# Two-layer encoder: three token mixers and a gated feed-forward block

A Trainium2 kernel in Tile, and a series of changes to it. Each change is traced through the code, then its result is given.

For each layer, `mixers` projects the normalised tokens, runs state-space pairs (`ssd_pair`), a Fourier-filtered convolution (`hymix`) and an S5 branch with `glu`, and merges the three through tanh gates; `ffn_up` and `ffn_down` follow. Weights stream from HBM into `raw` and are either used whole or split into a high and a low part, so that TensorE forms products in three partial sums. ScalarE and VectorE evacuate PSUM tiles of the tags `mm`, `ax` and `p5` into SBUF tags such as `fm` and `fw`. The strings in `FO` give the code order of the mixer steps, and with it the order in which the tiles of each tag are first written. Data dependencies and slot releases order everything else, and `tc.high_priority` only decides which ready instruction goes first.

## The inputs

The reference program's inputs, by name, type and shape:

~~~text
x: float32 [1, 256, 1024]
norm_mix: float32 [2, 1024]
w_in: float32 [2, 1024, 7712]
hy_short_w: float32 [2, 3, 1536]
hy_short_b: float32 [2, 1536]
hy_w1: float32 [2, 33, 64]
hy_b1: float32 [2, 64]
hy_freq: float32 [2, 2, 64]
hy_w2: float32 [2, 64, 64]
hy_b2: float32 [2, 64]
hy_w3: float32 [2, 64, 1024]
hy_decay: float32 [2, 1024]
hy_bias: float32 [2, 512]
s5_a_re: float32 [2, 2, 32, 64]
s5_a_im: float32 [2, 2, 32, 64]
s5_log_dt: float32 [2, 2, 32]
s5_b_re: float32 [2, 2, 32, 64, 16]
s5_b_im: float32 [2, 2, 32, 64, 16]
s5_c_re: float32 [2, 2, 32, 16, 64]
s5_c_im: float32 [2, 2, 32, 16, 64]
s5_d: float32 [2, 512]
s5_w_glu: float32 [2, 512, 512]
s5_b_glu: float32 [2, 512]
ssd_conv_w: float32 [2, 5, 1536]
ssd_conv_b: float32 [2, 1536]
ssd_a_log: float32 [2, 2, 16]
ssd_dt_bias: float32 [2, 2, 16]
ssd_d: float32 [2, 16]
ssd_norm: float32 [2, 1024]
p_a: float32 [2, 512, 1024]
p_b: float32 [2, 512, 1024]
p_c: float32 [2, 1024, 1024]
w_out: float32 [2, 1024, 1024]
norm_ffn: float32 [2, 1024]
ffn_up: float32 [2, 1024, 5632]
ffn_conv_w: float32 [2, 3, 5632]
ffn_conv_b: float32 [2, 5632]
ffn_down: float32 [2, 2816, 1024]
norm_final: float32 [1024]
~~~

## The kernel

This version passes the check below. Parts that the changes do not touch are left out, as marked.

~~~python
import math
from contextlib import ExitStack
import numpy as np
import concourse.bass as bass
import concourse.tile as tile
from concourse import mybir
from concourse._compat import with_exitstack
F32 = mybir.dt.float32
F32R = mybir.dt.float32r
I32 = mybir.dt.int32
AF = mybir.ActivationFunctionType
ALU = mybir.AluOpType
PSUM = bass.MemoryType.PSUM
DRAM = bass.MemoryType.DRAM
P = 128
L = 256
D = 1024
KD = 8
HT = 4
XT = 12
FT = 22
EPS = 1e-6
PV = {}
# ... lines 24 to 28 left out
NPV = _off
CO = {}
# ... lines 31 to 34 left out
NCO = _off
UNITS = {}
_off = 0
for _name, _n in (("xbc", 12), ("s5u", 4), ("hy", 12), ("z", 8), ("ga", 8), ("pa", 4), ("gc", 8), ("pc", 8),
                  ("glu", 2), ("gb", 8), ("pb", 4), ("wout", 8), ("up", 44), ("down", 22)):
    UNITS[_name] = _off
    _off += _n
NUNIT = _off
NFM = 33
RPRI = 20000
RU = 4
RF = 4
FO = ('xzzzzxeszbzeszezeseshbbbxxxxehsxhsexhefshhhhhhhhmkscaacdddddldvdvd', 'xezbzesbebzbxssexeqxxsxxhhhhehsfeszhxezsshhzhhhhmkdzadadlzdddvdvd')
GW = ((1, 'a', 0),)
TB = 1
TBO = 0
SPL = ((1, 'h', 10), (0, 'x', 10), (0, 'x', 11))
EG = 0
EM = 1
WARM = 0
PR = {'unit': 4000, 'split': 2000, 'hy_w': 1000, 'cv_w': 4000, 'ff_w': 4000, 'ssd': 1000, 'gen': 0, 'scaled': 2000, 'run': 20000}
SZ = ()
SX = (1,)
NRAW = 4
NHI = 3
NLO = 4
RSQRT = 1597463007.0
MAGIC = 12582912.0
TWO_PI = 2.0 * math.pi
PI_A = 6.28125
PI_B = 0.0019350051879882812
PI_C = TWO_PI - PI_A - PI_B
PI_F = 3.1415925
@with_exitstack
def encoder(ctx: ExitStack, tc: tile.TileContext, a: dict, out: bass.AP):
    nc = tc.nc
    NL = a["wts"].shape[0]
    pool = lambda name, bufs, **kw: ctx.enter_context(tc.tile_pool(name=name, bufs=bufs, **kw))
# ... lines 73 to 76 left out
    fw = pool("fw", 7)
    sb = pool("sb", 6)
    s5p = pool("s5p", 1)
    sp = pool("sp", 2)
    gp = pool("gp", 1)
    psm = pool("psm", 3, space=PSUM)
# ... lines 83 to 85 left out
    Q = {"S": nc.sync, "A": nc.scalar, "P": nc.gpsimd}
    KTQ, YQ, DKQ, UQ, WQ, RQ = (Q[c] for c in "PAPSSA")
    V, A, T, G = nc.vector, nc.scalar, nc.tensor, nc.gpsimd
    def fmt(name, dt=F32):
        return fm.tile([P, L], dt, tag="fm", name=name)
    def fwt(name, dt=F32):
        return fw.tile([P, 512], dt, tag="fw", name=name)
    def kdt(name):
        return sp.tile([P, 512], F32, tag="R", bufs=3, name=name)
    def sbt(name):
        return sb.tile([P, 512], F32, tag="sb", name=name)
    def s5t(name):
        return s5p.tile([P, L], F32, tag="s5t", bufs=7, name=name)
    def s5w(name):
        return s5p.tile([P, 512], F32, tag="s5w", bufs=5, name=name)
    def ax5(name):
        return ps5.tile([P, 512], F32, tag="p5", name=name)
    def aux(name):
        return psa.tile([P, 512], F32, tag="ax", name=name)
    def mmt(name):
        return psm.tile([P, 512], F32, tag="mm", name=name)
    TAGS = {"a": aux, "5": ax5, "m": mmt}
    def tt(o, x, y, op):
        V.tensor_tensor(out=o, in0=x, in1=y, op=op)
    def stt(o, x, s, y, op0, op1):
        V.scalar_tensor_tensor(out=o, in0=x, scalar=s, in1=y, op0=op0, op1=op1)
    def ts(o, x, s1, s2, op0, op1):
        V.tensor_scalar(out=o, in0=x, scalar1=s1, scalar2=s2, op0=op0, op1=op1)
    def act(o, x, f, **kw):
        A.activation(out=o, in_=x, func=f, **kw)
    MUL, ADD, SUB, MIN, MAX = ALU.mult, ALU.add, ALU.subtract, ALU.min, ALU.max
    cst = cp.tile([P, NCO], F32, name="cst")
    cc = lambda n, w: cst[:, CO[n]:CO[n] + w]
    ident, ones = cc("ident", 128), cc("ones", 128)
    triU, triL = cst[:, CO["tri"]:CO["tri"] + 128], cst[:, CO["tri"] + 128:CO["tri"] + 256]
    dft = cp.tile([P, 3, 512], F32, name="dft")
    pvt = cp.tile([P, NL * NPV], F32, name="pvt")
    xt = [[hp.tile([P, 512], F32, tag=f"xt{c}{hf}", name="xt") for hf in range(2)] for c in range(2)]
    nc.scalar.dma_start(out=cst, in_=a["consts"])
    if WARM:
        wz, wq = sbt("wz"), mmt("warm")
        V.memset(wz, 0.0)
        for _ in range(WARM):
            T.matmul(wq[:, 0:L], lhsT=wz[:, 0:P], rhs=wz[:, 0:L], start=True, stop=True)
    x0 = [fmt("xg") for m in range(KD)]
    for m in range(KD):
        (nc.sync if m % 2 == 0 else nc.scalar).dma_start(out=x0[m], in_=a["xT"][:, m])
    for c in range(2):
        for hf in range(2):
            nc.scalar.dma_start(out=xt[c][hf], in_=a["xtok"][c, :, hf * 512:(hf + 1) * 512])
    nc.scalar.dma_start(out=pvt, in_=a["pvec"])
    def pv(l, n, i):
        c = l * NPV + PV[n] + i
        return pvt[:, c:c + 1]
    def whole(l, u):
        raw = wp.tile([P, 1024], F32, tag="raw", bufs=NRAW, name="raw")
        WQ.dma_start(out=raw, in_=a["wts"][l, u])
        return raw
    def mac_whole(ps, w, acts):
        for k, x in enumerate(acts):
            T.matmul(ps, lhsT=w[:, k * P:(k + 1) * P], rhs=x, start=k == 0, stop=k == len(acts) - 1)
    def unit(l, u):
        raw = whole(l, u)
        hi = wp.tile([P, 1024], F32R, tag="whi", bufs=NHI, name="whi")
        lo = wp.tile([P, 1024], F32R, tag="wlo", bufs=NLO, name="wlo")
        with tc.high_priority(offset=PR["unit"]):
            A.copy(out=hi, in_=raw)
            tt(lo, raw, hi.bitcast(F32), SUB)
        return hi, lo
    def mac(ps, w, ks, acts, first=True, last=True):
        hi, lo = w
        n = len(ks)
        for i, (k, (xh, xl_)) in enumerate(zip(ks, acts)):
            wh = hi[:, k * P:(k + 1) * P]
            T.matmul(ps, lhsT=wh, rhs=xh, start=first and i == 0, stop=False)
            T.matmul(ps, lhsT=wh, rhs=xl_, start=False, stop=False)
        for i, (k, (xh, xl_)) in enumerate(zip(ks, acts)):
            T.matmul(ps, lhsT=lo[:, k * P:(k + 1) * P], rhs=xh, start=False, stop=last and i == n - 1)
    def mac_tok(ps, w, ks, acts, first, last, apart=False):
        hi, lo = w
        n = len(ks)
        for cs in (((0,), (1,)) if apart else ((0, 1),)):
# ... lines 168 to 172 left out
            for i, k in enumerate(ks):
                for c in cs:
                    T.matmul(ps[c], lhsT=acts[k][0][:, c * P:(c + 1) * P], rhs=lo[:, i * 512:(i + 1) * 512],
                             start=False, stop=last and i == n - 1)
    def tok_half(l, u0, hf, acts, ps):
        n = len(acts) // 2
        for j in range(n):
            mac_tok(ps, unit(l, u0 + hf * n + j), (2 * j, 2 * j + 1), acts, j == 0, j == n - 1, j == n - 1)
    def raw_group(l, us, acts, tiles):
        ps = [t_[:, :L] for t_ in tiles]
        split_ = isinstance(acts[0], tuple)
# ... lines 184 to 192 left out
        return ps
    def scaled(ps, rsb, name):
        o = fmt(name)
        with tc.high_priority(offset=0):
            tt(o, ps, rsb, MUL)
        return o
    def split(src, name, scale=None, hi=None, lo=None):
        with tc.high_priority(offset=PR["split"]):
            return split_(src, name, scale, hi, lo)
    def split_(src, name, scale=None, hi=None, lo=None):
        hi = fmt(name + "h", F32R) if hi is None else hi
        lo = fmt(name + "l", F32R) if lo is None else lo
        if scale is None:
            A.copy(out=hi, in_=src)
            tt(lo, src, hi.bitcast(F32), SUB)
        else:
            act(hi, src, AF.Copy, scale=scale)
            stt(lo, src, scale, hi.bitcast(F32), MUL, SUB)
        return hi, lo
    def small(name, shape=(P, 32)):
        return sp.tile(list(shape), F32, tag="sm", bufs=22, name=name)
    def pair2(name):
        return sp.tile([P, 2], F32, tag="nm", bufs=6, name=name)
    def newton(ms):
        rs, t_ = pair2("rs"), pair2("rt")
        ri = rs.bitcast(I32)
        ts(ri, ms.bitcast(I32), 1, None, ALU.logical_shift_right, ALU.bypass)
        ts(ri, ri, -1.0, RSQRT, MUL, ADD)
        for _ in range(3):
            tt(t_, rs, rs, MUL)
            stt(t_, t_, -0.5, ms, MUL, MUL)
            stt(rs, t_, 1.5, rs, ADD, MUL)
        return rs
    def rows(rs):
        pb = aux("rb")
        for c in range(2):
            T.matmul(pb[:, c * P:(c + 1) * P], lhsT=rs[:, c:c + 1].broadcast_to([P, P]), rhs=ident,
                     start=True, stop=True)
        return pb[:, 0:L]
    class Rms:
        def __init__(self, n, scale):
            self.n, self.m, self.scale = n, 0, scale
        def add(self, t_):
            with tc.high_priority(offset=RPRI):
                sq = fmt("sq")
                act(sq, t_, AF.Square, scale=self.scale)
                k, n = self.m, self.n
                if k < n - 1:
                    if k == 0:
                        self.acc = sq
                    else:
                        tt(self.acc, self.acc, sq, ADD)
                    sq = self.acc
                if k == n - 2:
                    self.ps = aux("ssq")
                if k >= n - 2:
                    for c in range(2):
                        T.matmul(self.ps[:, c:c + 1], lhsT=sq[:, c * P:(c + 1) * P], rhs=ones[:, 0:1],
                                 start=k == n - 2 and c == 0, stop=k == n - 1 and c == 1)
            self.m += 1
        def end(self):
            ms = pair2("ms")
            ts(ms, self.ps[:, 0:2], 1.0 / (P * self.n), EPS, MUL, ADD)
            return newton(ms)
    class Norm:
        def __init__(self, g):
            self.g, self.ssq = g, sp.tile([P, 2, 2], F32, tag="ssq", bufs=2, name="ssq")
            self.xg, self.raw, self.tabs = [None] * KD, [None] * KD, None
            self.gen = []
        def gain(self, m):
            return cc("g0", 8)[:, m:m + 1] if self.g == (0, "norm_mix") else pv(*self.g, m)
        def square(self, c, hf):
            junk = fwt("junk")
            act(junk, xt[c][hf], AF.Square, accum_out=self.ssq[:, hf, c:c + 1])
        def tile_(self, n, t_, m):
            return hp.tile([P, L], F32 if n == "xg" else F32R, tag=f"{t_}{m}", name=n)
        def pair(self, m, src):
            mix = self.g[1] == "norm_mix"
            hi, lo = (self.tile_("xh", "hx", m), self.tile_("xo", "hl", m)) if mix else (fmt("xh", F32R), fmt("xo", F32R))
            self.raw[m] = (hi, lo)
            if src is None:
                x = self.xg[m] = x0[m]
                V.tensor_scalar_mul(x, x, self.gain(m))
# ... lines 276 to 280 left out
        def whole(self, m, src):
            x = self.xg[m] = fmt("xg") if self.g[1] == "norm_mix" else self.tile_("xg", "hx", m)
            act(x, src, AF.Copy, scale=self.gain(m))
        def cols(self):
            ms = pair2("ms")
            tt(ms, self.ssq[:, 0], self.ssq[:, 1], ADD)
            ts(ms, ms, 1.0 / D, EPS, MUL, ADD)
            return newton(ms)
    def residual(hf, ps, nm):
        with tc.high_priority(offset=RPRI):
            pt = [aux("xT") for _ in range(2)] if nm.g else None
            for c in range(2):
                x = xt[c][hf]
                tt(x, x, ps[c], ADD)
                if nm.g:
                    for i in range(4):
                        o = (i % 2) * L + c * P
                        T.transpose(pt[i // 2][:, o:o + P], x[:, i * P:(i + 1) * P], ident)
            for f in (nm.pair, nm.whole) if nm.g else ():
                for i in range(4):
                    f(4 * hf + i, pt[i // 2][:, (i % 2) * L:(i % 2 + 1) * L])
            for c in range(2):
                nm.square(c, hf)
    def norm(l, nm, dt=None):
        with tc.high_priority(offset=RPRI):
            rs = nm.cols()
            rb = rows(rs)
            rsb = sp.tile([P, L], F32, tag="rsb", bufs=1, name="rsb") if dt is not None else fmt("rsb")
            A.copy(out=rsb, in_=rb)
            res = []
            for m in range(KD):
                h = fmt("hn") if dt is None else hp.tile([P, L], F32, tag=f"hh{m}", name="hn")
                tt(h, nm.xg[m], rsb, MUL)
                if dt is not None:
                    q = m % 4
                    T.matmul(dt[0][32 * q:32 * q + 32, 0:L], lhsT=dt[1][:, m], rhs=h, start=m < 4, stop=m >= 4)
                    res.append(h)
                    continue
                hi = hp.tile([P, L], F32R, tag=f"hh{m}", name="hh")
                lo = hp.tile([P, L], F32R, tag=f"hl{m}", name="hl")
                A.copy(out=hi, in_=h)
                tt(lo, h, hi.bitcast(F32), SUB)
                res.append((hi, lo))
            rsh = sp.tile([P, 2], F32, tag="rsh", bufs=1, name="rsh")
            if dt is not None:
                V.tensor_scalar_mul(rsh, rs, 0.5)
            return res, rsb, rsh
    def proj(l, u, h, name, alt=None):
        ps = (alt or mmt)(name)[:, :L]
        if isinstance(h[0], tuple):
            mac(ps, unit(l, u), range(KD), h)
        else:
            mac_whole(ps, whole(l, u), h)
        return ps
    def conv(ps, l, wn, bn, i, taps, nt, name):
        with tc.high_priority(offset=PR[wn]):
            return conv_(ps, l, wn, bn, i, taps, nt, name)
# ... lines 338 to 360 left out
    h2 = cp.tile([P, L], F32, name="h2")
    def features():
        hyf = cp.tile([P, 4], F32, name="hyf")
        nc.scalar.dma_start(out=hyf, in_=a["hyf"])
        zw = fwt("zw")[0:33, 0:L + P]
        nc.scalar.dma_start(out=zw, in_=a["zw"])
        w2 = fmt("w2")[:, 0:64]
        nc.scalar.dma_start(out=w2, in_=a["hy_w2"])
        ps = aux("f1")
        T.matmul(ps[:, :L], lhsT=zw[:, L:L + P], rhs=zw[:, 0:L], start=True, stop=True)
        y1 = fmt("y1")
        ts(y1, ps[:, :L], hyf[:, 0:1], hyf[:, 1:2], ADD, MUL)
        h1 = fmt("h1")
        reduce_sin(h1, y1, [P, L], "f")
        ps = aux("f2")
        for l in range(NL):
            T.matmul(ps[64 * l:64 * l + 64, :L], lhsT=w2[64 * l:64 * l + 64, :], rhs=h1[64 * l:64 * l + 64, :],
                     start=True, stop=True)
        y2 = fmt("y2")
        ts(y2, ps[:, :L], hyf[:, 2:3], hyf[:, 3:4], ADD, MUL)
        reduce_sin(h2, y2, [P, L], "f")
        nc.scalar.dma_start(out=dft, in_=a["dft"])
    def filter_loads(l):
        res = []
        for d in range(2):
            cols = slice(d * 512, (d + 1) * 512)
            w3 = fwt("w3")
            nc.scalar.dma_start(out=w3[64 * l:64 * l + 64], in_=a["hy_w3"][64 * l:64 * l + 64, cols])
            dec = fwt("dec")
            nc.scalar.dma_start(out=dec, in_=a["hy_decay"][l:l + 1, cols].broadcast_to([P, 512]))
            res.append((w3, dec))
        return res
    def hyena_filter(l, loads):
        hk = [[None, None], [None, None]]
        for d in range(2):
            w3, dec = loads[d]
            act(dec, dec, AF.Abs)
            for t in range(2):
                ex = fwt("ex")
                act(ex, dec, AF.Exp, scale=cst[:, CO["negt"] + t:CO["negt"] + t + 1])
                ps = aux("f3")
                T.matmul(ps, lhsT=h2[64 * l:64 * l + 64, t * P:(t + 1) * P], rhs=w3[64 * l:64 * l + 64],
                         start=True, stop=True)
                tt(ex, ps, ex, MUL)
                hk[t][d] = ex
        V.memset(hk[0][1][0:1, :], 0.0)
        asum = None
        for t in range(2):
            for d in range(2):
                ab = fwt("ab")
                act(ab, hk[t][d], AF.Abs)
                if asum is None:
                    asum = ab
                else:
                    tt(asum, asum, ab, ADD)
        ps = aux("ksum")
        for m in range(HT):
            T.matmul(ps[:, m:m + 1], lhsT=asum[:, m * P:(m + 1) * P], rhs=ones[:, 0:1], start=True, stop=True)
        rn = sp.tile([P, HT], F32, tag="rn", name="rn")
        V.reciprocal(out=rn, in_=ps[:, 0:HT])
        hs = []
        for t in range(2):
            hd = fwt("hd")
            tt(hd, hk[t][0], hk[t][1], SUB)
            tt(hk[t][0], hk[t][0], hk[t][1], ADD)
            hs.append((hk[t][0], hd))
        V.memset(hs[0][1][0:1, :], 0.0)
        wf = cst[:, CO["wf"]:CO["wf"] + 1]
        dk = dp.tile([P, 5, 512], F32, tag="dk", bufs=2, name="dk")
        K, kn = {}, {"r0": 0, "s0": 1, "n0": 2, "r1": 3, "s1": 4}
        def save(key):
            DKQ.dma_start(out=dk[:, kn[key]], in_=K[key])
        for key, n, f, which in (("r0", 0, 0, 0), ("ny", 1, 0, 0), ("r1", 0, 1, 0), ("s0", 2, 0, 1), ("s1", 2, 1, 1)):
            ps = aux("kf")
            for t in range(2):
                T.matmul(ps, lhsT=dft[:, n, t * 256 + f * P:t * 256 + (f + 1) * P], rhs=hs[t][which],
                         start=t == 0, stop=t == 1)
            if key == "ny":
                act(K["n0"][0:1], ps[0:1], AF.Copy, scale=1.0 / 512)
                save("n0")
                continue
            K[key] = fwt("K" + key)
            act(K[key], ps, AF.Copy, scale=wf if f == 0 else 2.0 / 512)
            save(key)
            if key == "r0":
                K["n0"] = fwt("Kn0")
                act(K["n0"], ps, AF.Copy, scale=wf)
        return dk, rn
    NG = 32
    s5a = cp.tile([P, 3, NL, NG], F32, name="s5a")
    nc.scalar.dma_start(out=s5a, in_=a["s5a"])
    bbt = [cp.tile([P, 2, 4, 33], F32, name=f"bbt{i}") for i in range(2)]
    for t_ in bbt:
        V.memset(t_, 0.0)
    def cmul(o_r, o_i, xr, xi, yr, yi, t, n):
        t1, t2, t3, t4 = t
        tt(t1, xr, yr, MUL)
        tt(t2, xi, yi, MUL)
        tt(t3, xr, yi, MUL)
        tt(t4, xi, yr, MUL)
        tt(o_r, t1, t2, SUB)
        tt(o_i, t3, t4, ADD)
    def s5_tables(l):
# ... lines 464 to 506 left out
        def powers(name, src):
            o = sp.tile([P, 3, NG, 8], F32, tag=name, bufs=1, name=name)
# ... lines 509 to 518 left out
        rho = sp.tile([P, NG], F32, tag="rho", bufs=2, name="rho")
# ... lines 520 to 535 left out
        for b in range(4):
# ... lines 537 to 549 left out
            dph.append(dp.tile([P, 2, 8, 32], F32, tag=f"dph{b}", bufs=2, name="dph"))
            DKQ.dma_start(out=dph[b], in_=ph)
        return fj, zp, rho, dph
    def s5_gen(l, b, tabs):
        with tc.high_priority(offset=PR["gen"]):
            return s5_gen_(l, b, tabs)
    def s5_gen_(l, b, tabs):
# ... lines 557 to 561 left out
        bc = gp.tile([P, 4, 4, 16], F32, tag="bc", bufs=2, name="bc")
        nc.scalar.dma_start(out=bc, in_=a["s5bc"][l, b])
        bs = gp.tile([P, 2, 4, 16], F32, tag="bs", bufs=2, name="bs")
        tt(bs, bc[:, 0::2], bc[:, 1::2], ADD)
        dd = gp.tile([P, 16], F32, tag="dd", bufs=2, name="dd")
        nc.scalar.dma_start(out=dd, in_=a["s5dd"][l, b])
        Z = gp.tile([P, 2, 4, 9, 16], F32, tag="Z", bufs=2, name="Z")
# ... lines 569 to 618 left out
        drk = dp.tile([P, 144], F32, tag="drk", name="drk")
# ... lines 620 to 628 left out
        return pm, Z, kt, rt, ph
    def s5_run(l, b, gen, U, y):
        with tc.high_priority(offset=PR["run"]):
            return s5_run_(l, b, gen, U, y)
    def s5_run_(l, b, gen, U, y):
        pm, Z, kt, rt, ph = gen
        ps = ax5("S")
# ... lines 636 to 678 left out
    def gelu2(y):
        sq = s5t("gsq")
        act(sq, y, AF.Square, scale=math.sqrt(0.044715))
        stt(sq, sq, 1.0, y, ADD, MUL)
        act(sq, sq, AF.Tanh, scale=math.sqrt(2.0 / math.pi))
        stt(y, sq, 1.0, y, ADD, MUL)
        return y
    def mixers(l, nm):
        wdt = fmt("wdt").rearrange("p (k h) -> p k h", h=32)
        bcs = sp.tile([P, 2, 32], F32, tag="bcs", bufs=1, name="bcs")
# ... lines 689 to 698 left out
        xr = sp.tile([P, 2, 32], F32, tag="d_xr", bufs=1, name="xr")
# ... lines 700 to 702 left out
        U = sp.tile([P, NG, 34], F32, tag="U", bufs=1, name="U")
# ... lines 704 to 731 left out
        dh = sp.tile([P, 8], F32, tag="dh", bufs=2, name="dh")
        nh = sp.tile([P, 8], F32, tag="nh", bufs=2, name="nh")
        cd = l * NPV + PV["ssd_d"]
        cn = l * NPV + PV["ssd_norm"]
        V.tensor_scalar_mul(dh, pvt[:, cd:cd + 8], 1.0 if l in SX else 0.5)
        V.tensor_scalar_mul(nh, pvt[:, cn:cn + 8], 1.0 if l in SZ else 0.5)
        g2, X2, BC, hy, ya, yb, xk, flt, gc = [], [None] * 8, [None] * 4, {}, [], [], [], [], []
        S, q = {}, 1.0 if l in SX else 0.25
        merged = [[[None] * 2 for _ in range(2)] for _ in range(2)]
        gen, gp_, gq = list(nm.gen), [], []
        sm = lambda n, t_=None: sp.tile([P, 2, 32], F32, tag="d_" + (t_ or n), bufs=1, name=n)
        e, z_, z2, dt = (sm(n) for n in ("e", "z_", "z2", "dt"))
        act(e, xr, AF.Abs)
        act(e, e, AF.Exp, scale=-1.0)
        ts(z2, e, 2.0, None, ADD, ALU.bypass)
        V.reciprocal(out=z2, in_=z2)
        tt(z_, e, z2, MUL)
        tt(z2, z_, z_, MUL)
        q_ = sm("q_", "e")
        ts(q_, z2, 1.0 / 15, None, MUL, ALU.bypass)
        for k in (13, 11, 9, 7, 5, 3):
            stt(q_, q_, 1.0 / k, z2, ADD, MUL)
        stt(q_, q_, 1.0, z_, ADD, MUL)
        V.tensor_scalar_max(xr, xr, 0.0)
        stt(dt, q_, 2.0, xr, MUL, ADD)
        ea = small("ea")
        act(ea, bcs[:, 1], AF.Exp)
        av = sm("av", "z_")
        stt(av, dt, -1.0, ea.unsqueeze(1).broadcast_to([P, 2, 32]), MUL, MUL)
        pc = aux("cs")
        for c in range(2):
            T.matmul(pc[0:32, 256 * c:256 * c + 256], lhsT=av[:, c], rhs=cst[:, CO["tri"]:CO["tri"] + 256],
                     start=True, stop=True)
        csr = fwt("csr")[0:32].rearrange("p (c d x) -> p c d x", c=2, d=2)
        A.copy(out=csr, in_=pc[0:32].rearrange("p (c d x) -> p c d x", c=2, d=2))
        drc = dp.tile([2, 16, 2, P], F32, tag="drc", name="drc")
        for d in range(2):
            nc.scalar.dma_start(out=drc[d], in_=csr[16 * d:16 * d + 16, :, d])
        pt = aux("csT")
        for c in range(2):
            for d in range(2):
                T.transpose(pt[:, 32 * (2 * c + d):32 * (2 * c + d) + 32], csr[:, c, d], ident[0:32, 0:32])
        ptv = pt[:, 0:128].rearrange("p (c d h) -> p c d h", c=2, d=2)
        csn = sp.tile([P, 2, 2, 16], F32, tag="csn", bufs=1, name="csn")
        for d in range(2):
            act(csn[:, d], ptv[:, :, d, 16 * d:16 * d + 16], AF.Copy, scale=-1.0)
        ob = small("ob", (P, 2, 16))
        for c in range(2):
            T.matmul(pt[:, 128 + 16 * c:144 + 16 * c], lhsT=ones, rhs=av[:, c, 16 * c:16 * c + 16], start=True,
                     stop=True)
            tt(ob[:, c], pt[:, 128 + 16 * c:144 + 16 * c], csn[:, c, c], ADD)
        dsub = small("dsub", (P, 2, 16))
        tt(dsub, csn[:, 1], csn[:, 0], SUB)
        def mix(kind, i, u, name):
            if (l, kind, i) not in SPL:
                return proj(l, u, hs, name)
            ps = proj(l, u, nm.raw, name)
            o = fmt(name)
            with tc.high_priority(offset=PR["scaled"]):
                tt(o, ps, rsb, MUL)
            return o
        def z(m):
            ps = mix("z", m, UNITS["z"] + m, "z")
            th = fmt("thz")
            if l in SZ:
                act(th, ps, AF.Silu)
            else:
                act(th, ps, AF.Tanh, scale=0.5)
                stt(th, th, 1.0, ps, ADD, MUL)
            szs.append(th)
        def s5(b):
            if b % 2 == 0:
                g2.append(sp.tile([P, L], F32, tag="yb5", bufs=4, name="yb"))
            s5_run(l, b, gen[b], U, g2[-1])
            if b % 2:
                gelu2(g2[-1])
        def xbc(i):
            ps = mix("x", i, UNITS["xbc"] + i, "xbc")
            c = conv(ps, l, "cv_w", "cv_b", i, 5, XT, "cv")
            if l in SX:
                act(c, c, AF.Silu)
                return c
            th = fmt("th")
            act(th, c, AF.Tanh, scale=0.5)
            stt(c, th, 1.0, c, ADD, MUL)
            return c
        def scores():
            for g in range(2):
                Bt, Ct = BC[g], BC[2 + g]
                for c in range(2):
                    ps = aux("sc")
                    T.matmul(ps[:, :L], lhsT=Bt[:, c * P:(c + 1) * P], rhs=Ct, start=True, stop=True)
                    su = sp.tile([P, 3, P], F32, tag=f"su{g}{c}", bufs=1, name="su")
                    dg, of = ps[:, c * P:(c + 1) * P], ps[:, (1 - c) * P:(2 - c) * P]
                    stt(su[:, 0], dg, q, triU, MUL, MUL)
                    stt(su[:, 1], dg, q, triL, MUL, MUL)
                    act(su[:, 2], of, AF.Copy, scale=q)
                    S[g, c] = su
        def filt():
            if l == 0:
                features()
            flt.append(hyena_filter(l, loads or filter_loads(l)))
        def hyena(i):
            ps = mix("h", i, UNITS["hy"] + (i - 8 if i >= 8 else i if i >= 4 else i + 8), "hy")
            hy[i] = conv(ps, l, "hy_w", "hy_b", i, 3, XT, "hc")
        def hymix():
            dk, rn = flt[0]
            for m in range(HT):
                tt(hy[4 + m], hy[8 + m], hy[4 + m], MUL)
            sT = []
            for t in range(2):
                ps = aux("sT")
                for m in range(HT):
                    T.transpose(ps[:, m * P:(m + 1) * P], hy[4 + m][:, t * P:(t + 1) * P], ident)
                s_ = fwt("sTs")
                A.copy(out=s_, in_=ps)
                sT.append(s_)
            Y = {}
            for f in range(2):
                pr, pi = aux("Sr"), aux("Si")
                for n, ps in ((0, pr), (1, pi)):
                    for t in range(2):
                        o = t * 256 + f * P
                        T.matmul(ps, lhsT=dft[:, n, o:o + P], rhs=sT[t], start=t == 0, stop=t == 1)
                K = {}
                for k, key in enumerate(("r", "s", "n")[:3 - f]):
                    K[f"{key}{f}"] = kdt("K")
                    DKQ.dma_start(out=K[f"{key}{f}"], in_=dk[:, 3 * f + k])
                K.setdefault("n1", K.get("r1"))
                yr, yi, t1 = fwt("Yr"), fwt("Yi"), fwt("Yt")
                tt(yr, pr, K[f"r{f}"], MUL)
                tt(t1, pi, K[f"s{f}"], MUL)
                tt(yr, yr, t1, SUB)
                t1 = fwt("Yt")
                tt(yi, pr, K[f"s{f}"], MUL)
                tt(t1, pi, K[f"n{f}"], MUL)
                tt(yi, yi, t1, ADD)
                Y[f], Y[2 + f] = yr, yi
            for m in range(HT):
                ps = aux("yh")
                for f in range(4):
                    T.matmul(ps[:, :L], lhsT=Y[f][:, m * P:(m + 1) * P],
                             rhs=dft[:, 2 * (f // 2), (f % 2) * 256:(f % 2) * 256 + 256], start=f == 0, stop=f == 3)
                act(hy[4 + m], hy[4 + m], AF.Copy, scale=pv(l, "hy_bias", m))
                stt(hy[4 + m], ps[:, :L], rn[:, m:m + 1], hy[4 + m], MUL, ADD)
                tt(hy[4 + m], hy[4 + m], hy[m], MUL)
                ya.append(split(hy[4 + m], "ya"))
        def xkeys():
            for c in range(2):
# ... lines 881 to 888 left out
                xk.append(row)
        def gates(branch, hf):
            with tc.high_priority(offset=0):
                ps = [mmt("gt") for _ in range(2)]
                full = (l, branch, hf) in GW
                if full:
                    for j in range(4):
                        w = whole(l, UNITS["g" + branch] + 4 * hf + j)
                        for i in range(2):
                            for c in range(2):
                                T.matmul(ps[c], lhsT=h[2 * j + i][:, c * P:(c + 1) * P], rhs=w[:, i * 512:(i + 1) * 512],
                                         start=j == 0 and i == 0, stop=j == 3 and i == 1)
                else:
                    tok_half(l, UNITS["g" + branch], hf, nm.raw, ps)
                res = []
                for c in range(2):
                    res.append([fmt("thg") for _ in range(2)])
                    for q in range(2):
                        act(res[-1][q], ps[c][:, q * L:(q + 1) * L], AF.Tanh, scale=0.5 if full else rsh[:, c:c + 1])
                return res
        def merge(branch, acts, hf, th=None):
            th = th or gates(branch, hf)
            pp = [TAGS[t_]("pp") for t_ in {"a": "mm", "b": "mm", "c": ("mm", "55")[hf]}[branch]]
            tok_half(l, UNITS["p" + branch], hf, acts, pp)
            for c in range(2):
                for q in range(2):
                    t_ = th[c][q]
                    stt(t_, t_, 1.0, pp[c][:, q * L:(q + 1) * L], ADD, MUL)
                    if branch == "a":
                        merged[hf][c][q] = t_
                    elif branch == "c":
                        stt(merged[hf][c][q], t_, rs[:, c:c + 1], merged[hf][c][q], MUL, ADD)
                    else:
                        tt(merged[hf][c][q], merged[hf][c][q], t_, ADD)
        sp_ = lambda n: sb.tile([P, 512], F32R, tag="sb", name=n)
        s5r = lambda n: s5p.tile([P, 512], F32R, tag="s5w", bufs=5, name=n)
        yc, rms = [], []
        def ssd_pair(hp_):
            with tc.high_priority(offset=PR["ssd"]):
                ssd_pair_(hp_)
        def ssd_pair_(hp_):
            g = hp_ // 4
            py = aux("py")
            R, heads = [], (2 * hp_, 2 * hp_ + 1)
            for hd in heads:
                R.append(sp.tile([P, 512], F32, tag="R", bufs=3, name="R").rearrange("p (d c x) -> p d c x", d=2, c=2))
                RQ.dma_start(out=R[-1], in_=drc[:, hd:hd + 1].rearrange("d h c x -> h d c x").broadcast_to([P, 2, 2, P]))
            for c in range(2):
                Ms = []
                for hd, R_ in zip(heads, R):
                    M = sp.tile([P, L], F32, tag="M", bufs=3, name="M")
                    Ms.append(M)
                    dg, of = M[:, c * P:(c + 1) * P], M[:, (1 - c) * P:(2 - c) * P]
                    stt(dg, R_[:, 1, c], dsub[:, c, hd:hd + 1], R_[:, 0, c], ADD, MIN)
                    act(dg, dg, AF.Exp, bias=csn[:, 0, c, hd:hd + 1])
                    w_ = sp.tile([P, P], F32, tag="w_", bufs=3, name="w_")
                    act(w_, S[g, c][:, 1], AF.Copy, scale=dt[:, c, 16 + hd:17 + hd])
                    stt(w_, S[g, c][:, 0], dt[:, c, hd:hd + 1], w_, MUL, ADD)
                    tt(dg, w_, dg, MUL)
                    act(of, R_[:, c, 1 - c], AF.Exp, bias=ob[:, c, hd:hd + 1])
                    stt(of, of, dt[:, c, 16 * c + hd:16 * c + hd + 1], S[g, c][:, 2], MUL, MUL)
                for h2_, hd in enumerate(heads):
                    T.matmul(py[64 * h2_:64 * h2_ + 64, :L],
                             lhsT=xk[c][hd // 8][:, (hd % 8) * 64:(hd % 8) * 64 + 64], rhs=Ms[h2_],
                             start=c == 0, stop=c == 1)
            y = X2[hp_]
            stt(y, y, dh[:, hp_:hp_ + 1], py[:, :L], MUL, ADD)
            tt(y, y, szs[hp_], MUL)
            t_ = (sp_ if hp_ < 5 else s5r)("yc")
            yc.append(split(y, "yc", nh[:, hp_:hp_ + 1], t_[:, 0:L], t_[:, L:2 * L]))
            if hp_ == 0:
                rms.append(Rms(8, 1.0 if l in SZ else 0.5))
            rms[0].add(y)
        def glu():
            gg = [split(x, "gb", 0.5) for x in g2]
            bh = small("bh", (P, 4))
            cg = l * NPV + PV["b_glu"]
            V.tensor_scalar_mul(bh, pvt[:, cg:cg + 4], 0.5)
            for m in range(HT):
                if m % 2 == 0:
                    w = unit(l, UNITS["glu"] + m // 2)
                ps = mmt("glu")[:, :L]
                mac(ps, w, range(4 * (m % 2), 4 * (m % 2) + 4), gg)
                th = fmt("thb")
                act(th, ps, AF.Tanh, scale=0.5, bias=bh[:, m:m + 1])
                stt(th, th, 1.0, g2[m], ADD, MUL)
                yb.append(split(th, "yb", 0.25))
        fill = {
            "z": [lambda m=m: z(m) for m in range(8)],
            "b": [lambda m=m: BC.__setitem__(m, xbc(8 + m)) for m in range(4)] + [scores],
            "x": [lambda m=m: X2.__setitem__(m, xbc(m)) for m in range(8)],
            "k": [xkeys],
            "f": [filt],
            "h": [lambda i=i: hyena(i) for i in (8, 9, 10, 11, 4, 5, 6, 7, 0, 1, 2, 3)],
            "m": [hymix],
            "v": [lambda f=f: merge("b", yb, f, gq.pop(0) if gq else None) for f in range(2)],
            "a": [lambda f=f: merge("a", ya, f, gp_.pop(0) if gp_ else None) for f in range(2)],
            "p": [lambda f=f: gp_.append(gates("a", f)) for f in range(2)],
            "q": [lambda f=f: gq.append(gates("b", f)) for f in range(2)],
            "l": [glu],
            "c": [lambda f=f: gc.append(gates("c", f)) for f in range(2)],
            "e": [lambda b=b: gen.append(s5_gen(l, b, tabs)) for b in range(len(nm.gen), 8)],
        }
        fill["s"] = [lambda b=b: s5(b) for b in range(8)]
        fill["d"] = [lambda p_=p_: ssd_pair(p_) for p_ in range(8)]
        for t_ in FO[l]:
            fill[t_].pop(0)()
            if t_ == "b" and len(fill[t_]) == 1:
                fill[t_].pop(0)()
        assert not any(v for k_, v in fill.items() if k_ not in "cpq")
        while len(gc) < 2:
            gc.append(gates("c", len(gc)))
        rs = rms[0].end()
        mg = []
        def merged_pairs(ms):
            for m in ms:
                if m % 2 == 0:
                    ps = aux("mT")
                hf, q, r = m // 4, m // 2 % 2, m % 2
                for c in range(2):
                    T.transpose(ps[:, r * L + c * P:r * L + (c + 1) * P], merged[hf][c][q][:, r * P:(r + 1) * P], ident)
                mg.append(split(ps[:, r * L:(r + 1) * L], "mg", 0.5))
        nm = Norm((l, "norm_ffn"))
        merge("c", yc, 0, gc[0])
        if EM:
            merged_pairs(range(4))
        merge("c", yc, 1, gc[1])
        if not EM:
            merged_pairs(range(4))
        wo = [[mmt("wo"), mmt("wo")], [mmt("wo"), ax5("wo")]]
        for h_ in range(2):
            for hf in range(2):
                for j in (2 * h_, 2 * h_ + 1):
                    if (h_, hf, j) == (0, 1, 1):
                        merged_pairs(range(4, 8))
                    mac_tok(wo[hf], unit(l, UNITS["wout"] + 4 * hf + j), (2 * j, 2 * j + 1), mg, j == 0, j == 3, j == 3)
                if h_:
                    residual(hf, wo[hf], nm)
        return nm
    def ffn_up(l, nm):
        h, rsb, _ = norm(l, nm)
        acts = []
        wide = {}
        VAL = [TAGS[c] for c in "55a"]
        def hi_slot(m):
            if m < 4:
                return sp.tile([P, L], F32R, tag="yb5", bufs=4, name="ach")
            if m < 7:
                return sp.tile([P, L], F32R, tag="M", bufs=3, name="ach")
            if m < 13:
                k, n, tag, bufs, w = (m - 7) // 2, (m - 7) % 2, "R", 3, 512
            elif m < 17:
                k, n, tag, bufs, w = 9, m - 13, "U", 1, 1024
            else:
                return None
            if k not in wide:
                wide[k] = sp.tile([P, w], F32R, tag=tag, bufs=bufs, name="ach")
            return wide[k][:, n * L:(n + 1) * L]
        ups = raw_group(l, [UNITS["up"] + u for u in range(RF)], nm.raw, [(mmt, ax5)[u % 2]("up") for u in range(RF)])
        for m in range(FT):
            r = 2 * m < RF
            ps = scaled(ups[2 * m], rsb, "up") if r else proj(l, UNITS["up"] + 2 * m, h, "up")
            gt = conv(ps, l, "ff_w", "ff_b", m, 3, 2 * FT, "fg")
            act(gt, gt, AF.Silu)
            ps = scaled(ups[2 * m + 1], rsb, "up") if r else proj(l, UNITS["up"] + 2 * m + 1, h, "up", VAL[m % len(VAL)])
            vl = conv(ps, l, "ff_w", "ff_b", FT + m, 3, 2 * FT, "fv")
            tt(gt, gt, vl, MUL)
            acts.append(split(gt, "ac", hi=hi_slot(m)))
        return acts
    def ffn_down(l, acts):
        nm = Norm((l + 1, "norm_mix") if l + 1 < NL else None)
        if TB and nm.g:
            with tc.high_priority(offset=TBO):
                nm.tabs = s5_tables(l + 1)
                nm.gen = [s5_gen(l + 1, b, nm.tabs) for b in range(EG)]
        for hf in range(2):
            ps = [mmt("dn"), mmt("dn") if hf == 0 else ax5("dn")]
            tok_half(l, UNITS["down"], hf, acts, ps)
            residual(hf, ps, nm)
        return nm
    nm = Norm((0, "norm_mix"))
    with tc.high_priority(offset=RPRI):
        for m in range(KD):
            nm.pair(m, None)
# ... lines 1073 to 1075 left out
    for l in range(NL):
        nm = mixers(l, nm)
        acts = ffn_up(l, nm)
        nm = ffn_down(l, acts)
    with tc.high_priority(offset=RPRI):
        gf = [fwt("gf") for _ in range(2)]
        for hf in range(2):
            nc.scalar.dma_start(out=gf[hf], in_=a["nf"][:, hf * 512:(hf + 1) * 512].broadcast_to([P, 512]))
        os_ = {}
        for hf in range(2):
            for c in range(2):
                os_[hf, c] = fwt("o")
                (V if hf == 0 else G).tensor_tensor(out=os_[hf, c], in0=xt[c][hf], in1=gf[hf], op=MUL)
        rs = nm.cols()
        for (hf, c), o in os_.items():
            if hf == c:
                act(o, o, AF.Copy, scale=rs[:, c:c + 1])
            else:
                V.tensor_scalar_mul(o, o, rs[:, c:c + 1])
            (nc.scalar if hf == c else nc.sync).dma_start(out=out[c, :, hf * 512:(hf + 1) * 512], in_=o)
def _constants():
# ... lines 1097 to 1111 left out
    c = np.concatenate([np.eye(128), np.ones((128, 128)), tri, tri.T, negt, wf, sgn, np.tile(np.eye(32), (4, 1))], 1).astype(np.float32)
# ... lines 1113 to 1118 left out
def _pack(w):
    k, m = w.shape
    return w.reshape(k // P, P, m // P, P).transpose(2, 1, 0, 3)
def _rows(w):
    return w.reshape(-1, 2, P, 2, 512).transpose(3, 0, 2, 1, 4)
def _layout(i):
    NL = i["w_in"].shape[0]
# ... lines 1126 to 1140 left out
        def put(name, arr):
            arr = arr.reshape(-1, P, 1024)
            n = arr.shape[0]
            wts[l, UNITS[name]:UNITS[name] + n] = arr.reshape(n, P, 1024)
# ... lines 1145 to 1185 left out
def kernel(**inputs):
# ... lines 1187 to 1193 left out
    for name, v in ins.items():
        arrays[f"in_{name}_dram"] = v
        aps[name] = nc.dram_tensor(f"in_{name}_dram", v.shape, _mybir.dt.from_np(v.dtype), kind="ExternalInput").ap()
    o = nc.dram_tensor("out_0_dram", (2, P, D), F32, kind="ExternalOutput").ap()
# ... lines 1198 to 1203 left out
~~~

## The check

Each version is built for the chip and then run in the instruction-level simulator with its race detector on. The run must end, and the outputs must be finite and agree with the reference within bounds. A version can fail by a data race (a PSUM bank conflict among them), a semaphore race, a deadlock, NaN or inf, wrong values, a read of memory that it has not written, or a refusal by the build. The simulator fills memory that was never written with NaN and refuses most reads of bytes that still belong to an earlier tile. Tile gives a tile its slot at its first write; tiles of one tag take their slots in the order in which the code first writes them, while other ready work may be reordered; a deadlock over slots is found when the kernel is built.

## Change 1, to the kernel above

~~~diff
--- before.py
+++ after.py
@@ -44,15 +44,15 @@
 RPRI = 20000
 RU = 4
 RF = 4
-FO = ('xzzzzxeszbzeszezeseshbbbxxxxehsxhsexhefshhhhhhhhmkscaacdddddldvdvd', 'xezbzesbebzbxssexeqxxsxxhhhhehsfeszhxezsshhzhhhhmkdzadadlzdddvdvd')
+FO = ('xzzzzxehszzezeszbesebsbbxxxxehsxhsexhefshshhhhhhhmkcaacdddddldvdvd', 'xezbzesbebzsbsxeexqxxsxxhxhhhehsfzeszhezsshhhhhhmkdzdzadadldvdddv')
 GW = ((1, 'a', 0),)
+SPL = ()
+WARM = 0
+EG = 0
+EM = 0
 TB = 1
 TBO = 0
-SPL = ((1, 'h', 10), (0, 'x', 10), (0, 'x', 11))
-EG = 0
-EM = 1
-WARM = 0
-PR = {'unit': 4000, 'split': 2000, 'hy_w': 1000, 'cv_w': 4000, 'ff_w': 4000, 'ssd': 1000, 'gen': 0, 'scaled': 2000, 'run': 20000}
+PR = {'unit': 4000, 'split': 8000, 'hy_w': 8000, 'cv_w': 4000, 'ff_w': 4000, 'ssd': 1000, 'gen': 0, 'scaled': 2000, 'run': 20000}
 SZ = ()
 SX = (1,)
 NRAW = 4
@@ -231,7 +231,7 @@
         return pb[:, 0:L]
     class Rms:
         def __init__(self, n, scale):
-            self.n, self.m, self.scale = n, 0, scale
+            self.ps, self.n, self.m, self.scale = aux("ssq"), n, 0, scale
         def add(self, t_):
             with tc.high_priority(offset=RPRI):
                 sq = fmt("sq")
@@ -243,8 +243,6 @@
                     else:
                         tt(self.acc, self.acc, sq, ADD)
                     sq = self.acc
-                if k == n - 2:
-                    self.ps = aux("ssq")
                 if k >= n - 2:
                     for c in range(2):
                         T.matmul(self.ps[:, c:c + 1], lhsT=sq[:, c * P:(c + 1) * P], rhs=ones[:, 0:1],
@@ -253,7 +251,7 @@
         def end(self):
             ms = pair2("ms")
             ts(ms, self.ps[:, 0:2], 1.0 / (P * self.n), EPS, MUL, ADD)
-            return newton(ms)
+            return rows(newton(ms))
     class Norm:
         def __init__(self, g):
             self.g, self.ssq = g, sp.tile([P, 2, 2], F32, tag="ssq", bufs=2, name="ssq")
@@ -916,13 +914,8 @@
                     stt(t_, t_, 1.0, pp[c][:, q * L:(q + 1) * L], ADD, MUL)
                     if branch == "a":
                         merged[hf][c][q] = t_
-                    elif branch == "c":
-                        stt(merged[hf][c][q], t_, rs[:, c:c + 1], merged[hf][c][q], MUL, ADD)
                     else:
                         tt(merged[hf][c][q], merged[hf][c][q], t_, ADD)
-        sp_ = lambda n: sb.tile([P, 512], F32R, tag="sb", name=n)
-        s5r = lambda n: s5p.tile([P, 512], F32R, tag="s5w", bufs=5, name=n)
-        yc, rms = [], []
         def ssd_pair(hp_):
             with tc.high_priority(offset=PR["ssd"]):
                 ssd_pair_(hp_)
@@ -954,11 +947,6 @@
             y = X2[hp_]
             stt(y, y, dh[:, hp_:hp_ + 1], py[:, :L], MUL, ADD)
             tt(y, y, szs[hp_], MUL)
-            t_ = (sp_ if hp_ < 5 else s5r)("yc")
-            yc.append(split(y, "yc", nh[:, hp_:hp_ + 1], t_[:, 0:L], t_[:, L:2 * L]))
-            if hp_ == 0:
-                rms.append(Rms(8, 1.0 if l in SZ else 0.5))
-            rms[0].add(y)
         def glu():
             gg = [split(x, "gb", 0.5) for x in g2]
             bh = small("bh", (P, 4))
@@ -996,9 +984,16 @@
             if t_ == "b" and len(fill[t_]) == 1:
                 fill[t_].pop(0)()
         assert not any(v for k_, v in fill.items() if k_ not in "cpq")
+        rm = Rms(8, 1.0 if l in SZ else 0.5)
+        for x in X2:
+            rm.add(x)
         while len(gc) < 2:
             gc.append(gates("c", len(gc)))
-        rs = rms[0].end()
+        rs = rm.end()
+        yc = []
+        for m in range(8):
+            stt(X2[m], X2[m], nh[:, m:m + 1], rs, MUL, MUL)
+            yc.append(split(X2[m], "yc"))
         mg = []
         def merged_pairs(ms):
             for m in ms:
@@ -1055,8 +1050,12 @@
             tt(gt, gt, vl, MUL)
             acts.append(split(gt, "ac", hi=hi_slot(m)))
         return acts
-    def ffn_down(l, acts):
+    def ffn_down(l, acts, os_):
         nm = Norm((l + 1, "norm_mix") if l + 1 < NL else None)
+        if not nm.g:
+            gf = [s5w("gf") for _ in range(2)]
+            for hf in range(2):
+                nc.scalar.dma_start(out=gf[hf], in_=a["nf"][:, hf * 512:(hf + 1) * 512].broadcast_to([P, 512]))
         if TB and nm.g:
             with tc.high_priority(offset=TBO):
                 nm.tabs = s5_tables(l + 1)
@@ -1065,7 +1064,11 @@
             ps = [mmt("dn"), mmt("dn") if hf == 0 else ax5("dn")]
             tok_half(l, UNITS["down"], hf, acts, ps)
             residual(hf, ps, nm)
+            for c in range(0 if nm.g else 2):
+                os_[hf, c] = sbt("o")
+                tt(os_[hf, c], xt[c][hf], gf[hf], MUL)
         return nm
+    os_ = {}
     nm = Norm((0, "norm_mix"))
     with tc.high_priority(offset=RPRI):
         for m in range(KD):
@@ -1076,16 +1079,8 @@
     for l in range(NL):
         nm = mixers(l, nm)
         acts = ffn_up(l, nm)
-        nm = ffn_down(l, acts)
+        nm = ffn_down(l, acts, os_)
     with tc.high_priority(offset=RPRI):
-        gf = [fwt("gf") for _ in range(2)]
-        for hf in range(2):
-            nc.scalar.dma_start(out=gf[hf], in_=a["nf"][:, hf * 512:(hf + 1) * 512].broadcast_to([P, 512]))
-        os_ = {}
-        for hf in range(2):
-            for c in range(2):
-                os_[hf, c] = fwt("o")
-                (V if hf == 0 else G).tensor_tensor(out=os_[hf, c], in0=xt[c][hf], in1=gf[hf], op=MUL)
         rs = nm.cols()
         for (hf, c), o in os_.items():
             if hf == c:
~~~

The change normalises `X2` before splitting it into `yc` in `fm`, reads `rs` from PSUM, reorders `FO`, changes priorities, empties `SPL`, and moves `gf` and `os_` into `s5w` and `sb` inside `ffn_down`. Two things are to be checked: whether the `fm` tiles live together around `yc`, `gc` and `merged` fit `NFM`, and whether the `ax` slot behind `rs` stays held through its eight reads without blocking.

`X2`, `gc` and `merged` hold eight `fm` tiles each. `yc.append(split(X2[m], "yc"))` adds two per step, and `X2[m]` leaves after `tt(lo, src, hi.bitcast(F32), SUB)`. At `m` = 7 the tag holds 16 gate tiles, one `X2` tile and 16 `yc` tiles: 33, and `NFM = 33`. Layer 0's `glu` also reaches 33, with 8 `X2`, 16 `thg`, 8 `gb` and the first `thb`. The pairs coded after `glu` write no `fm` tile, so they can run and give back their `szs` slots. That `thb` empties one of three `mm` slots, the fourth `glu` group runs, and eight `gb` slots return for `yb`. After `glu`, `X2`, `thg` and `yb` take 32 slots. The four gate tiles of each `merge("b", ...)` pass through the last slot in turn, since `pp[0]` can be summed in the third `mm` slot beside the two `gt` tiles, and each gate tile leaves once it is added into `merged`. All three points fit.

`rs` is a view of the `ax` tile `rb`, written once `ts(ms, self.ps[:, 0:2], ...)` has read `ssq`. From there to the eighth `stt(X2[m], X2[m], nh[:, m:m + 1], rs, MUL, MUL)`, `split` takes only `fm` tiles, and the gates before it take `mm`. `aux("mT")` follows in code order, so the eight reads wait on no later `ax` tile. Each `stt` has one PSUM input, within VectorE's limit of one.

In the last `ffn_down`, `gf` takes two of five `s5w` slots and `o` four of six `sb` slots.

Verdict: it passes the check.

Result: the version passed the check.

## Change 2, on top of change 1

~~~diff
--- before.py
+++ after.py
@@ -40,7 +40,7 @@
     UNITS[_name] = _off
     _off += _n
 NUNIT = _off
-NFM = 33
+NFM = 32
 RPRI = 20000
 RU = 4
 RF = 4
~~~

The change lowers `NFM` from 33 to 32 and leaves everything else as it was. Two things are to be checked: whether the `fm` tiles live at once while `X2` is scaled and split into `yc`, beside `gc` and `merged`, fit 32 slots, and whether the `fm` tiles that `ffn_up` keeps in `acts`, with its working tiles, fit 32 slots.

`merged` and `gc` keep 16 `fm` tiles through the `yc` loop. In code order, at `m` = 7 there are also 14 earlier `yc` tiles, `X2[7]` and its own pair: 33 for 32 slots; `X2[7]` cannot leave before its `lo` exists, but the first `yc` tiles can, once the ready matmuls of both `merge("c", ...)` calls have read them. In `ffn_up`, `hi_slot` serves `m` < 17 from other tags, so at `m` = 21 there are 21 `lo`, 4 `hi`, `gt` and the last pair: 28, which fits.

Layer 0's `glu` comes earlier in `fm` order. `caac` in `FO` has left 16 `thg` tiles, `X2` holds 8, and `gg` adds 8 `gb` tiles: 32, with none left for the first `thb`.

Groups 0, 1 and 2 of `glu` hold all three `mm` slots until `act(th, ps, AF.Tanh, ...)` reads them. That read writes `thb`, which waits for `fm`. The `gb` tiles wait for group 3, which waits for an `mm` slot. `X2` waits for `sq` and `yc`, `gc` for `yc`, and `merged` for `yb`, all later `fm` tiles. The circle is closed, so the build stops here, before `yc`.

Verdict: it deadlocks.

Result: the version deadlocked.

~~~text
DeadlockException: Deadlock detected!
Tile bc_7481 (needed by I-7482, InstDMACopy from kernel.py::561) is waiting for a slot of tag 'bc' (without tag= or offset=, a tile's tag is its name) of pool 'gp' (bufs=2); all of that tag's slots are held by bc_7210, bc_7332.
Tile dd_7485 (needed by I-7486, InstDMACopy from kernel.py::565) is waiting for a slot of tag 'dd' (without tag= or offset=, a tile's tag is its name) of pool 'gp' (bufs=2); all of that tag's slots are held by dd_7214, dd_7336.
Tile glu_3362 (needed by I-3363, InstMatmult from kernel.py::160) is waiting for a slot of tag 'mm' of pool 'psm' (bufs=3); all of that tag's slots are held by glu_3296, glu_3316, glu_3342.
[cut]
~~~

## Change 3, on top of change 1

~~~diff
--- before.py
+++ after.py
@@ -40,14 +40,14 @@
     UNITS[_name] = _off
     _off += _n
 NUNIT = _off
-NFM = 33
+NFM = 32
 RPRI = 20000
 RU = 4
 RF = 4
 FO = ('xzzzzxehszzezeszbesebsbbxxxxehsxhsexhefshshhhhhhhmkcaacdddddldvdvd', 'xezbzesbebzsbsxeexqxxsxxhxhhhehsfzeszhezsshhhhhhmkdzdzadadldvdddv')
 GW = ((1, 'a', 0),)
 SPL = ()
-WARM = 0
+WARM = 5
 EG = 0
 EM = 0
 TB = 1
@@ -737,15 +737,14 @@
         S, q = {}, 1.0 if l in SX else 0.25
         merged = [[[None] * 2 for _ in range(2)] for _ in range(2)]
         gen, gp_, gq = list(nm.gen), [], []
-        sm = lambda n, t_=None: sp.tile([P, 2, 32], F32, tag="d_" + (t_ or n), bufs=1, name=n)
-        e, z_, z2, dt = (sm(n) for n in ("e", "z_", "z2", "dt"))
+        sm = lambda n: sp.tile([P, 2, 32], F32, tag="d_" + n, bufs=1, name=n)
+        e, z_, z2, q_, dt, av = (sm(n) for n in ("e", "z_", "z2", "q_", "dt", "av"))
         act(e, xr, AF.Abs)
         act(e, e, AF.Exp, scale=-1.0)
         ts(z2, e, 2.0, None, ADD, ALU.bypass)
         V.reciprocal(out=z2, in_=z2)
         tt(z_, e, z2, MUL)
         tt(z2, z_, z_, MUL)
-        q_ = sm("q_", "e")
         ts(q_, z2, 1.0 / 15, None, MUL, ALU.bypass)
         for k in (13, 11, 9, 7, 5, 3):
             stt(q_, q_, 1.0 / k, z2, ADD, MUL)
@@ -754,7 +753,6 @@
         stt(dt, q_, 2.0, xr, MUL, ADD)
         ea = small("ea")
         act(ea, bcs[:, 1], AF.Exp)
-        av = sm("av", "z_")
         stt(av, dt, -1.0, ea.unsqueeze(1).broadcast_to([P, 2, 32]), MUL, MUL)
         pc = aux("cs")
         for c in range(2):
~~~

The change lowers `NFM` to 32, sets `WARM` to 5 so the warm-up matmuls are emitted, and gives `q_` and `av` their own tags. Two things are to be checked: whether the `fm` tiles live at once around `X2`, `yc`, `gc` and `merged` fit 32 slots, and whether the warm-up matmuls read only written bytes of `wz` and return the `sb` and `mm` slots for later tiles.

The `yc` loop keeps 8 `merged` and 8 `gc` tiles in `fm`. In code order its last step adds `X2[7]`, 14 finished `yc` tiles and two new ones, 33 against `NFM = 32`, but `glu` writes its `fm` tiles earlier. In layer 0 `caac` precedes `l`, so 16 `thg` tiles and the 8 of `X2` are held when `gg` writes 8 `gb` tiles. All 32 slots are taken, and the first `thb` waits.

`psm` has 3 slots, and groups 0 to 2 of `glu` fill them. Group 0's slot returns only after the activation that writes this `thb`. Group 3 needs that slot, and the `gb` tiles are released only after group 3. `X2`, `gc` and `merged` are released through `sq`, `yc` and `yb`, which follow `thb` in the tag. Nothing in the circle can move, so the build ends in a deadlock.

The warm-up is clean. `V.memset(wz, 0.0)` covers all 512 columns, five matmuls read columns 0 to 127 and 0 to 255, and after the fifth both slots return. `d_q_` and `d_av` add 512 bytes per partition, and the lost `fm` slot frees 1 KiB.

Verdict: it deadlocks.

Result: the version deadlocked.

~~~text
DeadlockException: Deadlock detected!
Tile bc_7489 (needed by I-7490, InstDMACopy from kernel.py::561) is waiting for a slot of tag 'bc' (without tag= or offset=, a tile's tag is its name) of pool 'gp' (bufs=2); all of that tag's slots are held by bc_7218, bc_7340.
Tile dd_7493 (needed by I-7494, InstDMACopy from kernel.py::565) is waiting for a slot of tag 'dd' (without tag= or offset=, a tile's tag is its name) of pool 'gp' (bufs=2); all of that tag's slots are held by dd_7222, dd_7344.
Tile glu_3370 (needed by I-3371, InstMatmult from kernel.py::160) is waiting for a slot of tag 'mm' of pool 'psm' (bufs=3); all of that tag's slots are held by glu_3304, glu_3324, glu_3350.
[cut]
~~~
